# Two-layer transformer trunk: spatial gating, dense FFN, retention and mixture of experts

A Trainium2 kernel in raw Bass, and a series of changes to it. Each change is traced through the code, then its result is given.

The SP queue streams weight units into rings of raw buffers: nine slots for the dense part and eleven for the experts. The scalar engine rounds each unit other than the modulation ones to a high part, the vector engine (or GpSimd for some blocks) subtracts to get a low part, and the tensor engine combines high and low parts in three matmuls. Modulation blocks are accumulated by the vector engine in two alternating slots of `acc` and summed over partitions by the tensor engine into bank 3; for the first four blocks the tensor engine's `row_sum` handles the second half and `add_row` adds it in. Eight experts run in hardware loops of 33 units, each gathering its tokens, running gate, up and down units, and scattering the result. Counting semaphores such as `raw_full`, `split_hi`, `units_dve`, `units_pe` and `acc_summed` order all engines.

## The inputs

The reference program's inputs, by name, type and shape:

~~~text
x: float32 [1, 256, 1024]
c: float32 [1, 1024]
positions: int32 [1, 256]
ada_w: float32 [2, 1024, 6144]
ada_b: float32 [2, 6144]
mix_norm_g: float32 [2, 1024]
ffn_norm_g: float32 [2, 1024]
sgu_w_in: float32 [1, 1024, 4096]
sgu_ln_g: float32 [1, 2048]
sgu_ln_b: float32 [1, 2048]
sgu_w_s: float32 [1, 8, 128, 128]
sgu_b_s: float32 [1, 8, 128]
sgu_w_out: float32 [1, 2048, 1024]
ffn_w_gate_up: float32 [1, 1024, 5632]
ffn_w_down: float32 [1, 2816, 1024]
ret_w_in: float32 [1, 1024, 6144]
ret_w_out: float32 [1, 2048, 1024]
moe_w_router: float32 [1, 1024, 8]
moe_b_router: float32 [1, 8]
moe_w_gate_up: float32 [1, 8, 1024, 5632]
moe_w_down: float32 [1, 8, 2816, 1024]
final_norm_g: float32 [1024]
~~~

## The kernel

This version passes the check below. Parts that the changes do not touch are left out, as marked.

~~~python
import concourse.bass as bass
from concourse import mybir
from contextlib import ExitStack
import numpy as np
P = 128
D_MODEL = 1024
SEQ = 256
NCH = SEQ // P
KT = D_MODEL // P
SGU = 2 * D_MODEL
HEADS, DK, DV = 4, 256, 512
RET_IN = 2 * HEADS * DK + 2 * HEADS * DV
FFN = ((8 * D_MODEL // 3 + 127) // 128) * 128
NE = 8
EPS = 1e-6
UNIT = 2048
STEPS = FFN // 256
FU = 3 * STEPS
DENSE_RING, MOE_RING, SPLIT_RING = 9, 11, 3
MAGIC = 1.5 * 2.0 ** 23
TWO_PI_HI, TWO_PI_MID = 6.28125, 0.0019350051879882812
TWO_PI_LO = 2 * np.pi - TWO_PI_HI - TWO_PI_MID
SIN_MAX = 3.1415925
def ffn_unit(kind, s):
    if kind == "D":
        return 3 * s + 6 if s <= STEPS - 3 else FU - STEPS + s
    return 2 * s + max(0, s - 2) + (kind == "B")
FFN_ORDER = sorted([(ffn_unit(k, s), k, s) for k in "ABD" for s in range(STEPS)])
FFN_ADA = {("A", 1): 20, ("B", 1): 21, ("A", 2): 22, **{("B", s): 21 + s for s in range(2, STEPS)}}
W_SGU_IN = 0
W_SGU_OUT = W_SGU_IN + 16
W_FFN = W_SGU_OUT + 8
W_RET_IN = W_FFN + FU
W_RET_OUT = W_RET_IN + 24
W_MOE = W_RET_OUT + 8
def dense_stream():
    out, a, w = [], 0, 0
    def ada(n):
        nonlocal a
        for _ in range(n):
            out.append(("A", a // 2, a % 2))
            a += 1
    def split(n):
        nonlocal w
        for _ in range(n):
            out.append(("W", w))
            w += 1
    ada(8)
    for _ in range(8):
        split(2)
        ada(1)
    for j in range(8):
        split(1)
        ada(int(j % 2 == 0))
    for _, k, s in FFN_ORDER:
        split(1)
        ada(int((k, s) in FFN_ADA))
    split(2)
    for b in range(1, 12):
        split(1)
        ada(int(b == 1))
        split(1)
        ada(1)
    for j in range(8):
        split(1)
        ada(int(j % 2 == 0))
    return out
STREAM = dense_stream()
N_DENSE = len(STREAM)
W_AT = {u[1]: n for n, u in enumerate(STREAM) if u[0] == "W"}
W_AT.update({W_MOE + u: N_DENSE + u for u in range(3)})
A_AT = {2 * u[1] + u[2]: n for n, u in enumerate(STREAM) if u[0] == "A"}
SLOT_ORDER = [(N_DENSE + i) % DENSE_RING for i in range(DENSE_RING)] + [9, 10]
SPATIAL_BANKS = [(5, 6), (5, 6), (0, 1), (5, 6)]
POOL_BLOCKS = (1, 2, 3, 4, 8, 9, 10, 11)
BLOCK_BANKS = [(0, 1), (2, 4)]
ADA_BANK = 3
def trunk(nc, t, out):
    f32, f32r, i32, u32 = mybir.dt.float32, mybir.dt.float32r, mybir.dt.int32, mybir.dt.uint32
    ALU, ACT, AX = mybir.AluOpType, mybir.ActivationFunctionType, mybir.AxisListType
    ctx = ExitStack()
    with ctx:
        base = nc.sbuf_base if not callable(nc.sbuf_base) else nc.sbuf_base()
        base = (base + 63) // 64 * 64
        def at(name, shape, dt, off):
            return nc.alloc_sbuf_tensor_at(name, [P, *shape], dt, offset=base + off)
        def sem(name):
            return ctx.enter_context(nc.semaphore(name))
        KB = 1024
        RAW0, HI0, LO0 = 0, 88 * KB, 112 * KB
# ... lines 91 to 100 left out
        a_lo = at("a_lo", [2, 2, SEQ], f32r, ATL0)
        acc = at("acc", [2, 512], f32, E0)
        acc0 = at("acc0", [2, 512], f32, E0 + 4 * KB)
        gate1 = at("gate1", [D_MODEL], f32, E0 + 8 * KB)
# ... lines 105 to 136 left out
        def little(name, shape, dt=f32):
            n = int(np.prod(shape)) * 4
            small[0] += (-small[0]) % 32
            r = at(name, shape, dt, small[0])
            small[0] += n
            return r
# ... lines 143 to 172 left out
        bank = [ctx.enter_context(nc.psum_tensor(f"bank{i}", [P, 512], f32)) for i in range(8)]
# ... lines 174 to 200 left out
        T_DENSE = 8 + STEPS + 8
        T_SGU, T_FFN, T_RET = 0, 8, 8 + STEPS
        def rhs(tile, kk, n0, n1, width):
            return tile[:, kk * width + n0:kk * width + n1]
        block = ctx.enter_context(nc.Block())
        @block.sync
        def _(sp):
            def ada_source(k, half):
                layer, b = divmod(k, 12)
                return columns(t["ada_w"][layer], b, half)
            def columns(w, b, half):
                return w.rearrange("(p k) n -> p k n", p=P)[:, 4 * half:4 * half + 4, 512 * b:512 * b + 512]
            def rows(w, j):
                return w[256 * j:256 * j + 256, :].rearrange("(k p) n -> p k n", p=P)
# ... lines 215 to 225 left out
            sp.dma_start(vecs[:, 32:40], t["c"].rearrange("a (p k) -> p (a k)", p=P)).then_inc(s_vec, 16)
            sp.dma_start(cst[:], t["consts"].rearrange("p (k n) -> p k n", k=4)).then_inc(s_cst, 16)
            for n, unit in enumerate(STREAM):
                slot_n, full = raw[n % DENSE_RING], raw_full[n % DENSE_RING]
                if DENSE_RING <= n < DENSE_RING + 8:
                    sp.wait_ge(acc_summed, (n - DENSE_RING) // 2 + 1)
                elif n >= DENSE_RING:
                    sp.wait_ge(units_dve, n - DENSE_RING + 1)
                if unit[0] == "A":
                    _, k, half = unit
# ... lines 236 to 273 left out
            def expert_load(e, u, kind, s):
                gu = t["moe_w_gate_up"][0][bass.ds(e, 1)].rearrange("a k n -> (a k) n")
                dn = t["moe_w_down"][0][bass.ds(e, 1)].rearrange("a k n -> (a k) n")
                k = SLOT_ORDER[u % MOE_RING]
                ffn_load(raw[k], gu, dn, kind, s, raw_full[k])
            for u, kind, s in FFN_ORDER[:MOE_RING]:
                if u < DENSE_RING:
                    sp.wait_ge(units_dve, N_DENSE + u - DENSE_RING + 1)
                elif u == DENSE_RING:
                    sp.wait_ge(mod_ready, 24)
                    sp.wait_ge(x_ready, 6)
                expert_load(0, u, kind, s)
            with sp.Fori(0, NE - 1) as e:
                for u, kind, s in FFN_ORDER[MOE_RING:]:
                    sp.wait_ge(units_dve, e * FU + (N_DENSE + u - MOE_RING + 1))
                    expert_load(e, u, kind, s)
                for u, kind, s in FFN_ORDER[:MOE_RING]:
                    sp.wait_ge(units_dve, e * FU + (N_DENSE + FU + u - MOE_RING + 1))
                    expert_load(e + 1, u, kind, s)
            for u, kind, s in FFN_ORDER[MOE_RING:]:
                sp.wait_ge(units_dve, (NE - 1) * FU + N_DENSE + u - MOE_RING + 1)
                expert_load(NE - 1, u, kind, s)
            sp.wait_ge(slots_ready, 1)
            n_most = sp.value_load(most_i[0:1, 0:1], min_val=0, max_val=SEQ)
            with sp.If(n_most > P):
                with sp.Fori(0, NE) as e:
                    for u, kind, s in FFN_ORDER:
                        sp.wait_ge(units_dve, e * FU + (NE * FU + N_DENSE + u - MOE_RING + 1))
                        expert_load(e, u, kind, s)
            sp.wait_ge(x_ready, 7)
            sp.dma_start(fin_g[:], t["final_norm_g"].rearrange("(a n) -> a n", a=1).to_broadcast([P, D_MODEL])) \
                .then_inc(s_fing, 16)
            for c in range(NCH):
                sp.wait_ge(fin_ready, c + 1)
                sp.dma_start(out[0, P * c:P * c + P, :], yacc[:, c, :]).then_inc(s_out, 16)
            sp.wait_ge(s_out, 16 * NCH)
        def raw_times(n):
            return 16 * (n // DENSE_RING + 1)
        def moe_raw_times(k, u, experts):
            before = sum(1 for n in range(N_DENSE) if n % DENSE_RING == k) if k < DENSE_RING else 0
            return experts * (16 * FU // MOE_RING) + 16 * (before + u // MOE_RING + 1)
        @block.scalar
        def _(act):
            copy = ACT.Copy
            roots = [0]
            def take_root(c0, c1):
                act.wait_ge(var_ready, roots[0] + 1)
                nc.scalar.activation(root[:, c0:c1], rstd[:, c0:c1], ACT.Sqrt).then_inc(root_ready, 1)
                roots[0] += 1
            def split(w):
                n = W_AT[w]
                act.wait_ge(raw_full[n % DENSE_RING], raw_times(n))
                if w >= SPLIT_RING:
                    act.wait_ge(units_pe, w - SPLIT_RING + 1)
                nc.scalar.activation(hi[w % SPLIT_RING][:], raw[n % DENSE_RING][:], copy).then_inc(split_hi, 1)
            def moe_split(u, e_units, experts):
                k, w = SLOT_ORDER[u % MOE_RING], W_MOE + u
                act.wait_ge(raw_full[k], moe_raw_times(k, u, experts))
                act.wait_ge(units_pe, e_units + (w - SPLIT_RING + 1))
                nc.scalar.activation(hi[w % SPLIT_RING][:], raw[k][:], copy).then_inc(split_hi, 1)
# ... lines 334 to 340 left out
            def norm_hi(k, c):
                for half in range(2):
                    act.wait_ge(val_ready, 4 * k + 2 * c + half + 1)
                    nc.scalar.activation(h_hi[:, 4 * half:4 * half + 4, P * c:P * c + P],
                                         val_t[:, 4 * half:4 * half + 4, P * c:P * c + P], copy).then_inc(h_hi_ready, 1)
            tables = [0]
            def root_table():
                nc.scalar.activation(warm[:, tables[0]:tables[0] + 1], ones[:, 0:1], ACT.Sqrt)
                tables[0] += 1
# ... lines 350 to 359 left out
            def down_hi(i, psum, free):
                act.wait_ge(t_done, i + 1)
                if free is not None:
                    act.wait_ge(units_pe, free)
                nc.scalar.activation(a_hi[:, (i - T_SGU) % 2, :, :], psum[:].rearrange("p (k n) -> p k n", k=2),
                                     copy).then_inc(at_hi, 1)
            act.wait_ge(s_vec, 80)
            nc.scalar.activation(sc[:], vecs[:, 32:40], ACT.Silu).then_inc(sc_ready, 1)
            act.wait_ge(s_cst, 16)
            root_table()
            for c in range(NCH):
                squares(0, c)
                take_root(c, c + 1)
            def gating_gelu(b):
                act.wait_ge(units_pe, W_SGU_IN + 2 * b + 2)
                for c in range(NCH):
                    dst = (v_sb if b < 4 else u_sb)[:, c, 512 * (b % 4):512 * (b % 4) + 512]
                    nc.scalar.activation(dst, bank[BLOCK_BANKS[b % 2][c]][:], ACT.Gelu_apprx_tanh).then_inc(gelu_done, 1)
# ... lines 378 to 407 left out
            def ffn_hi(s, units, t0, parity, chunks):
                act.wait_ge(t_done, t0 + (s + 1))
                act.wait_ge(units_pe, units + (ffn_unit("D", s - 2) + 1 if s >= 2 else 0))
                n = P * chunks
                nc.scalar.activation(a_hi[:, parity, :, 0:n], bank[2][:, 0:2 * n].rearrange("p (k n) -> p k n", k=2),
                                     copy).then_inc(at_hi, 1)
# ... lines 414 to 426 left out
            def qk_copy(b):
                for c in range(NCH):
                    act.wait_ge(qk_tr, 2 * b + c + 1)
                    dst = (q_t if b < 2 else k_t)[:, 4 * (b % 2):4 * (b % 2) + 4, P * c:P * c + P]
                    nc.scalar.activation(dst, bank[5 + c][:].rearrange("p (k n) -> p k n", k=4),
                                         copy).then_inc(qk_ready, 1)
            def ret_v(b):
                act.wait_ge(units_pe, W_RET_IN + 2 * b + 2)
                for c in range(NCH):
                    nc.scalar.activation(rv[:, c, 512 * (b - 4):512 * (b - 4) + 512], bank[BLOCK_BANKS[b % 2][c]][:],
                                         copy).then_inc(ret_act, 1)
# ... lines 438 to 479 left out
            def gathered_hi(n):
                for half in range(2):
                    kts = slice(4 * half, 4 * half + 4)
                    act.wait_ge(gval_ready, n * 2 + (half - 1))
                    nc.scalar.activation(h_hi[:, kts, 0:P], gval[:, kts, :], copy).then_inc(g_hi_ready, 1)
            def take_output(units):
                act.wait_ge(units_pe, units + W_MOE)
                for half in range(2):
                    nc.scalar.activation(y_hi[:, 512 * half:512 * half + 512], bank[4 + half][:], copy).then_inc(y_out, 1)
# ... lines 489 to 534 left out
        def _(pool):
            nc.gpsimd.memset(acc0[:, :, :], 0.0).then_inc(acc0_zero, 1)
            def load_ln_rows(j):
                for i, name in enumerate(("sgu_ln_g", "sgu_ln_b")):
                    pool.dma_start(ln_rows[:, j % 2, i, :], t[name][0:1, 512 * j:512 * j + 512]
                                   .to_broadcast([P, 512])).then_inc(ln_full[j % 2], 16)
# ... lines 541 to 558 left out
            def split(w):
                n = W_AT[w]
                pool.wait_ge(units_dve, n)
                pool.wait_ge(split_hi, w + 1)
                pool.wait_ge(units_pe, w - SPLIT_RING + 1)
                nc.gpsimd.tensor_tensor(lo[w % SPLIT_RING][:], raw[n % DENSE_RING][:],
                                        hi[w % SPLIT_RING][:].bitcast(f32), ALU.subtract).then_inc(units_dve, 1)
            pool.wait_ge(y_blk, 4)
            pool.dma_start(trig[:, 0, 0, :], t["inv_freq"].to_broadcast([P, P])).then_inc(s_invf, 16)
# ... lines 568 to 580 left out
        def _(dve):
            seq = [0]
            def link(ins):
                seq[0] += 1
                ins.then_inc(dve_seq, 1)
                dve.wait_ge(dve_seq, seq[0])
            V = nc.vector
            roots = [0]
            def rsqrt(src, c0, c1, scale):
                var, r, s = rstd[:, c0:c1], root[:, c0:c1], step_t[:, c0:c1]
                V.tensor_scalar(var, src, scale, EPS, ALU.mult, ALU.add).then_inc(var_ready, 1)
                roots[0] += 1
                dve.wait_ge(root_ready, roots[0])
                link(V.reciprocal(r, r))
                link(V.tensor_tensor(s, r, r, ALU.mult))
                link(V.tensor_tensor(s, s, var, ALU.mult))
                link(V.tensor_scalar(s, s, -0.5, 1.5, ALU.mult, ALU.add))
                link(V.tensor_tensor(var, r, s, ALU.mult))
            def split(w):
                n = W_AT[w]
                dve.wait_ge(split_hi, w + 1)
                if w >= SPLIT_RING:
                    dve.wait_ge(units_pe, w - SPLIT_RING + 1)
                V.tensor_tensor(lo[w % SPLIT_RING][:], raw[n % DENSE_RING][:], hi[w % SPLIT_RING][:].bitcast(f32),
                                ALU.subtract).then_inc(units_dve, 1)
            chain = [None, None]
            def ada(i):
                n = A_AT[i]
                k, half = divmod(i, 2)
                dve.wait_ge(raw_full[n % DENSE_RING], raw_times(n))
                if half == 0:
                    dve.wait_ge(acc0_full[k % 2], 16 * (k // 2 + 1))
                    if k >= 2:
                        dve.wait_ge(acc_summed, k - 1)
                for kk in range(4):
                    for side in range(2):
                        cols = slice(256 * side, 256 * side + 256)
                        a, first = acc[:, k % 2, cols], half == 0 and kk == 0
                        if not first:
                            dve.wait_ge(*chain[side])
                        ins = V.scalar_tensor_tensor(
                            out=a, in0=raw[n % DENSE_RING][:, 512 * kk + 256 * side:512 * kk + 256 * side + 256],
                            scalar=sc[:, 4 * half + kk:4 * half + kk + 1],
                            in1=acc0[:, k % 2, cols] if first else a, op0=ALU.mult, op1=ALU.add)
                        if side == 1 and first:
                            ins.then_inc(acc0_used, 1)
                            chain[side] = (acc0_used, k + 1)
                        elif side == 1 and kk == 3 and k >= 4:
                            ins.then_inc(units_dve, 1)
                            chain[side] = (units_dve, n + 1)
                        else:
                            seq[0] += 1
                            ins.then_inc(dve_seq, 1)
                            chain[side] = (dve_seq, seq[0])
            def add_row(k):
                dve.wait_ge(row_summed, k + 1)
                dve.wait_ge(*chain[0])
                dve.wait_ge(*chain[1])
                V.tensor_tensor(acc[0:1, k % 2, :], acc[0:1, k % 2, :], bank[k % 3][0:1, :], ALU.add) \
                    .then_inc(units_dve, 2)
            def mod(k):
                dve.wait_ge(acc_summed, k + 1)
                layer, b = divmod(k, 12)
                part, half = divmod(b, 2)
                if part in (2, 5):
                    dst, src = (gate1 if part == 2 else gate2)[:, 512 * half:512 * half + 512], bank[ADA_BANK][:]
                else:
                    i = {0: 0, 1: 1, 3: 2, 4: 3}[part]
                    rows = slice(64 * half, 64 * half + 64)
                    dst, src = mods[rows, layer, i, :], bank[ADA_BANK][rows, 0:KT]
                V.tensor_copy(dst, src).then_inc(mod_ready, 1)
            def normalize(k, c):
                dve.wait_ge(ss_ready, 2 * k + c + 1)
                rsqrt(ssq[:, c:c + 1], c, c + 1, 1.0 / D_MODEL)
                V.tensor_scalar(xn[:, c, :], x_sb[:, c, :], rstd[:, c:c + 1], None, ALU.mult).then_inc(xn_ready, 1)
            def norm_scale(k):
                layer, second = divmod(k, 2)
                dve.wait_ge(mod_ready, 12 * layer + (4 if not second else 10))
                dve.wait_ge(s_vec, 80)
                link(V.tensor_scalar(mulv[:], mods[:, layer, 2 * second + 1, :], 1.0, None, ALU.add))
                link(V.tensor_tensor(mulv[:], mulv[:], vecs[:, 8 * k:8 * k + 8], ALU.mult))
            def norm_values(k, c):
                layer, second = divmod(k, 2)
                for half in range(2):
                    j = 2 * c + half
                    dve.wait_ge(tr_ready, 4 * k + j + 1)
                    for q in range(4):
                        kt = 4 * half + q
                        last = V.tensor_scalar(val_t[:, kt, P * c:P * c + P], bank[4 + j][:, P * q:P * q + P],
                                               mulv[:, kt:kt + 1], mods[:, layer, 2 * second, kt:kt + 1],
                                               ALU.mult, ALU.add)
                    last.then_inc(val_ready, 1)
                if k < 3:
                    for half in range(2):
                        dve.wait_ge(h_hi_ready, 4 * k + 2 * c + half + 1)
                        at4 = (slice(None), slice(4 * half, 4 * half + 4), slice(P * c, P * c + P))
                        V.tensor_tensor(h_lo[at4], val_t[at4], h_hi[at4].bitcast(f32), ALU.subtract).then_inc(h_ready, 1)
            def residual_norm(k, gate, units, w):
                norm_scale(k)
                dve.wait_ge(first_chunk, k)
                add_output(gate, 0)
                normalize(k, 0)
                if w is not None:
                    norm_values(k, 0)
                dve.wait_ge(units_pe, units)
                add_output(gate, 1)
                if w is None:
                    norm_values(k, 0)
                normalize(k, 1)
                norm_values(k, 1)
                if w is not None:
                    dve.wait_ge(units_dve, W_AT[w + 1] + 1)
            def down_lo(i, psum):
                dve.wait_ge(at_hi, i + 1)
                V.tensor_tensor(a_lo[:, i % 2, :, :], psum[:].rearrange("p (k n) -> p k n", k=2),
                                a_hi[:, i % 2, :, :].bitcast(f32), ALU.subtract).then_inc(at_ready, 1)
            def add_output(gate, c):
                for half in range(2):
                    cols = slice(512 * half, 512 * half + 512)
                    y = out_tmp[:, 2 * c + half, :]
                    link(V.tensor_tensor(y, bank[4 + 2 * c + half][:], gate[:, cols], ALU.mult))
                    last = V.tensor_tensor(x_sb[:, c, cols], x_sb[:, c, cols], y, ALU.add)
                last.then_inc(x_ready, 1)
            dve.wait_ge(sc_ready, 1)
            for k in range(4):
                ada(2 * k)
                add_row(k)
                if k == 3:
                    mod(2)
                    split(W_SGU_IN)
                elif k:
                    mod(k - 1)
                    normalize(0, k - 1)
            mod(3)
            norm_scale(0)
            norm_values(0, 0)
            split(W_SGU_IN + 1)
            norm_values(0, 1)
            ada(8)
            def gating_out(j):
                dve.wait_ge(fv_done, j + 1)
                dve.wait_ge(gelu_done, 8 + 2 * (j + 1))
                for c in range(NCH):
                    for g in range(2):
                        u = u_sb[:, c, 512 * j + 256 * g:512 * j + 256 * g + 256]
                        last = V.scalar_tensor_tensor(out=u, in0=bank[SPATIAL_BANKS[j][c]][:, 256 * g:256 * g + 256],
                                                      scalar=bs_t[:, 2 * j + g:2 * j + g + 1], in1=u,
                                                      op0=ALU.add, op1=ALU.mult)
                last.then_inc(y_blk, 1)
            for b in range(1, 8):
                split(W_SGU_IN + 2 * b)
                split(W_SGU_IN + 2 * b + 1)
                ada(8 + b)
                if b == 3:
                    dve.wait_ge(ws_tr, 1)
                    V.tensor_copy(bs_t[:], bank[7][:, 0:8])
                    V.tensor_copy(ws_t[:, 0:4, :], bank[5][:].rearrange("p (g n) -> p g n", g=4)).then_inc(ws_ready, 1)
                    V.tensor_copy(ws_t[:, 4:8, :], bank[6][:].rearrange("p (g n) -> p g n", g=4)).then_inc(ws_ready, 1)
                if b % 2 and b > 1:
                    mod(4 + b // 2 - 1)
                if b - 1 < 4:
                    for c in range(NCH):
# ... lines 743 to 754 left out
            split(W_SGU_OUT)
            ada(16)
            split(W_SGU_OUT + 1)
            for j in range(1, 4):
# ... lines 759 to 773 left out
            def ffn_act(s, silu0, tile, chunks):
                for c in range(chunks):
                    dve.wait_ge(silu_done, silu0 + (chunks * s + c + 1))
                    b = c if chunks == 2 else s % 2
                    last = V.tensor_tensor(tile[:, s % 2, c, :], tile[:, s % 2, c, :], bank[b][:, 256:512], ALU.mult)
                last.then_inc(act_ready, 1)
            def ffn_lo(s, t0, parity, chunks):
                dve.wait_ge(at_hi, t0 + (s + 1))
                n = P * chunks
                V.tensor_tensor(a_lo[:, parity, :, 0:n], bank[2][:, 0:2 * n].rearrange("p (k n) -> p k n", k=2),
                                a_hi[:, parity, :, 0:n].bitcast(f32), ALU.subtract).then_inc(at_ready, 1)
# ... lines 785 to 821 left out
            def rotate(b):
                dve.wait_ge(units_pe, W_RET_IN + 2 * b + 2)
                for c in range(NCH):
# ... lines 825 to 834 left out
                    link(V.tensor_tensor(r2, t2, cos, ALU.mult))
                    V.tensor_tensor(r2, r2, rope_tmp[:, :, :], ALU.add).then_inc(rope_done, 1)
                    dve.wait_ge(rope_done, 2 * b + c + 1)
            def score(h):
# ... lines 839 to 859 left out
            for b in range(1, 12):
# ... lines 861 to 879 left out
                if b in POOL_BLOCKS:
                    dve.wait_ge(units_dve, W_AT[W_RET_IN + 2 * b + 1] + 1)
                    ada(32 + b)
            split(W_RET_OUT)
# ... lines 884 to 912 left out
            link(ins)
            V.tensor_tensor(m_sel[:, :, :], oh[:, 0, :, :], oh[:, 1, :, :], ALU.add).then_inc(sel_ready, 1)
            dve.wait_ge(exp_done, 1)
            link(V.tensor_scalar(wts[:, :, 2], wts[:, :, 1], 1.0, None, ALU.add))
# ... lines 917 to 932 left out
            def moe_split(u, units):
                k, w = SLOT_ORDER[u % MOE_RING], W_MOE + u
                dve.wait_ge(split_hi, units + (w + 1))
                dve.wait_ge(units_pe, units + (w - SPLIT_RING + 1))
                V.tensor_tensor(lo[w % SPLIT_RING][:], raw[k][:], hi[w % SPLIT_RING][:].bitcast(f32),
                                ALU.subtract).then_inc(units_dve, 1)
            def pick_tokens(e):
                for c in range(NCH):
                    last = V.tensor_scalar(pick[:, c, :], iota, slot[:, c, bass.ds(e, 1)], None, ALU.is_equal)
                last.then_inc(pick_ready, 1)
            def gathered_values(n):
                for half in range(2):
                    dve.wait_ge(gathered, n * 2 + (half - 1))
                    for kt in range(4 * half, 4 * half + 4):
                        last = V.tensor_scalar(gval[:, kt, :], bank[6 + half][:, P * (kt % 4):P * (kt % 4) + P],
                                               mulv[:, kt:kt + 1], mods[:, 1, 2, kt:kt + 1], ALU.mult, ALU.add)
                    last.then_inc(gval_ready, 1)
            def gathered_lo(n):
                for half in range(2):
                    kts = slice(4 * half, 4 * half + 4)
                    dve.wait_ge(g_hi_ready, n * 2 + (half - 1))
                    V.tensor_tensor(h_lo[:, kts, 0:P], gval[:, kts, :], h_hi[:, kts, 0:P].bitcast(f32),
                                    ALU.subtract).then_inc(g_ready, 1)
            def scatter_add(n, c, col, b):
                dve.wait_ge(scattered, n)
                for half in range(2):
                    cols = slice(512 * half, 512 * half + 512)
                    last = V.scalar_tensor_tensor(out=yacc[:, c, cols], in0=bank[b + half][:],
                                                  scalar=gates[:, c, bass.ds(col, 1)], in1=yacc[:, c, cols],
                                                  op0=ALU.mult, op1=ALU.add)
                last.then_inc(yacc_done, 1)
                dve.wait_ge(yacc_done, n)
            def output_lo(n):
                dve.wait_ge(y_out, n * 2)
                for half in range(2):
                    cols = slice(512 * half, 512 * half + 512)
                    last = V.tensor_tensor(y_lo[:, cols], bank[4 + half][:], y_hi[:, cols].bitcast(f32), ALU.subtract)
                last.then_inc(y_split, 1)
            def expert(e, units, steps, one, turn, final):
                for u, kind, s in FFN_ORDER:
                    if u >= 3:
                        moe_split(u, units)
                    if u in (3, 5):
                        c = (u - 3) // 2
                        scatter_add(turn * NCH + (c + 1), c, e, 6)
                    if u == 25:
                        dve.wait_ge(pick_tr, one + 1)
                        pick_tokens(e + 1)
                    if u == 30:
                        dve.wait_ge(g_ready, turn * 2 + 2)
                        gathered_values(turn + 2)
                    for s2 in range(STEPS):
                        if u == ffn_unit("B", s2) + 2:
                            ffn_act(s2, steps + NCH * STEPS, mact, 1)
                            if s2 >= 1:
                                ffn_lo(s2 - 1, steps + T_DENSE, (s2 - 1) % 2, 1)
                    if u == ffn_unit("B", STEPS - 1) + 2:
                        gathered_lo(turn + 2)
                ffn_lo(STEPS - 1, steps + T_DENSE, (STEPS - 1) % 2, 1)
                if not final:
                    moe_split(0, units + FU)
                    moe_split(1, units + FU)
                output_lo(turn + 2)
                if not final:
                    moe_split(2, units + FU)
            def last_scatter(n):
                scatter_add(n + 1, 0, NE, 6)
                scatter_add(n + 2, 1, NE, 4)
# ... lines 1001 to 1011 left out
                V.tensor_scalar(slot[:, :, :], slot[:, :, :], float(P), None, ALU.subtract).then_inc(slots_ready, 1)
                dve.wait_ge(slots_ready, 2)
                pick_tokens(0)
                gathered_values(NE + 2)
                gathered_lo(NE + 2)
                for u in range(3):
                    moe_split(u, NE * FU)
                output_lo(NE + 2)
                with dve.Fori(0, NE - 1) as e:
                    expert(e, e * FU + NE * FU, e * STEPS + NE * STEPS, e + NE, e + NE + 1, False)
                expert(NE - 1, (2 * NE - 1) * FU, (2 * NE - 1) * STEPS, 2 * NE - 1, 2 * NE, True)
                last_scatter(NCH * (2 * NE + 1))
            for c in range(NCH):
                link(V.tensor_tensor(yacc[:, c, :], yacc[:, c, :], gate2[:], ALU.mult))
                V.tensor_tensor(x_sb[:, c, :], x_sb[:, c, :], yacc[:, c, :], ALU.add).then_inc(x_ready, 1)
            dve.wait_ge(s_fing, 16)
            for c in range(NCH):
                dve.wait_ge(ss_ready, 8 + c + 1)
                rsqrt(ssq[:, c:c + 1], c, c + 1, 1.0 / D_MODEL)
                V.scalar_tensor_tensor(out=yacc[:, c, :], in0=x_sb[:, c, :], scalar=rstd[:, c:c + 1], in1=fin_g[:],
                                       op0=ALU.mult, op1=ALU.mult).then_inc(fin_ready, 1)
        @block.tensor
        def _(pe):
            mm, tr = nc.tensor.matmul, nc.tensor.transpose
            def in_part(w, half, b, c):
                wh, wl = hi[w % SPLIT_RING], lo[w % SPLIT_RING]
                for kk in range(4):
                    kt = 4 * half + kk
                    ah, al = h_hi[:, kt, P * c:P * c + P], h_lo[:, kt, P * c:P * c + P]
                    cols = slice(512 * kk, 512 * kk + 512)
                    mm(bank[b][:], ah, wh[:, cols], start=kt == 0, stop=False)
                    mm(bank[b][:], ah, wl[:, cols], start=False, stop=False)
                    last = mm(bank[b][:], al, wh[:, cols], start=False, stop=kt == KT - 1)
                return last
            def in_unit(w, half, banks, chunks):
                for c in range(chunks):
                    last = in_part(w, half, banks[c], c)
                last.then_inc(units_pe, 1)
            def down_part(w, parity, first, final, c):
                wh, wl = hi[w % SPLIT_RING], lo[w % SPLIT_RING]
                for kk in range(2):
                    ah, al = (a[:, parity, kk, P * c:P * c + P] for a in (a_hi, a_lo))
                    for half in range(2):
                        o = bank[4 + 2 * c + half][:]
                        cols = slice(1024 * kk + 512 * half, 1024 * kk + 512 * half + 512)
                        mm(o, ah, wh[:, cols], start=first and kk == 0, stop=False)
                        mm(o, ah, wl[:, cols], start=False, stop=False)
                        last = mm(o, al, wh[:, cols], start=False, stop=final and kk == 1)
                return last
            def down_unit(w, parity, first, final, chunks):
                for c in range(chunks):
                    last = down_part(w, parity, first, final, c)
                last.then_inc(units_pe, 1)
# ... lines 1065 to 1071 left out
            def first_block(k, w, banks):
                if k:
                    norm_transposes(k, 0)
                for c in range(NCH):
                    pe.wait_ge(h_ready, 4 * k + 2 * c + 2)
                    for half in range(2):
# ... lines 1078 to 1080 left out
                        if c == 1:
                            last.then_inc(units_pe, 1)
                        elif half == 0 and k:
                            norm_transposes(k, 1)
            def unit_here(w):
                pe.wait_ge(units_dve, W_AT[w] + 1)
            def tile_of(a, c, kt):
                return a[:, c, :].rearrange("p (q k) -> p k q", k=KT)[:, kt, :]
            def norm_transposes(k, c):
                for j in (2 * c, 2 * c + 1):
                    half = j % 2
                    pe.wait_ge(xn_ready, 2 * k + c + 1)
                    for q in range(4):
                        kt = 4 * half + q
                        last = tr(bank[4 + j][:, P * q:P * q + P], tile_of(xn, c, kt), ident)
                    last.then_inc(tr_ready, 1)
            def ada_sum(k):
                pe.wait_ge(units_dve, A_AT[2 * k + 1] + 1)
                if k:
                    pe.wait_ge(mod_ready, k)
                a = acc[:, k % 2, :]
                if (k % 12) // 2 in (2, 5):
                    mm(bank[ADA_BANK][:], ones, a, start=True, stop=True).then_inc(acc_summed, 1)
                else:
                    rows = slice(64 * (k % 2), 64 * (k % 2) + 64)
                    cols = a.rearrange("p (q k) -> p k q", k=KT)
                    for kt in range(KT):
                        last = mm(bank[ADA_BANK][rows, kt:kt + 1], cols[:, kt, :], ones[:, 0:1], start=True, stop=True)
                    last.then_inc(acc_summed, 1)
            def row_sum(k):
                n = A_AT[2 * k + 1]
                pe.wait_ge(raw_full[n % DENSE_RING], raw_times(n))
                b = bank[k % 3]
                if k == 3:
                    pe.wait_ge(units_dve, 2)
                for kk in range(4):
                    last = mm(b[0:1, :], sc[:, 4 + kk:5 + kk], raw[n % DENSE_RING][:, 512 * kk:512 * kk + 512],
                              start=kk == 0, stop=kk == 3)
                last.then_inc(row_summed, 1)
            pe.wait_ge(sc_ready, 1)
            for k in range(4):
                row_sum(k)
                if k == 0:
                    pe.wait_ge(s_cst, 16)
                else:
                    ada_sum(k - 1)
            norm_transposes(0, 0)
            ada_sum(3)
            norm_transposes(0, 1)
            def weights_transposed():
                pe.wait_ge(ws_masked, 1)
                tr(bank[7][:, 0:8], bs_rows[0:8, :], ident[0:8, 0:8])
                for g in range(8):
                    last = tr(bank[5 + g // 4][:, P * (g % 4):P * (g % 4) + P], ws_raw[:, g, :], ident)
                last.then_inc(ws_tr, 1)
            def spatial(j):
                pe.wait_ge(v_ready, j + 1)
                pe.wait_ge(ws_ready, 2)
                if j == 2:
                    pe.wait_ge(gelu_done, 14)
                elif j:
                    pe.wait_ge(y_blk, j if j == 1 else 2)
                for c in range(NCH):
                    for g in range(2):
                        last = mm(bank[SPATIAL_BANKS[j][c]][:, 256 * g:256 * g + 256], ws_t[:, 2 * j + g, :],
                                  v_sb[:, c, 512 * j + 256 * g:512 * j + 256 * g + 256], start=True, stop=True)
                last.then_inc(fv_done, 1)
            first_block(0, W_SGU_IN, BLOCK_BANKS[0])
            weights_transposed()
            for b in range(1, 8):
                if b >= 2:
                    pe.wait_ge(gelu_done, 2 * (b - 1))
                for half in range(2):
                    w = W_SGU_IN + 2 * b + half
                    unit_here(w)
                    in_unit(w, half, BLOCK_BANKS[b % 2], NCH)
                    if half == 0 and b % 2 == 0 and b:
                        ada_sum(4 + b // 2 - 1)
                if b >= 6:
                    spatial(b - 6)
            spatial(2)
            ada_sum(7)
            spatial(3)
            def down_transposes(j, src, b):
                for kk in range(2):
                    for c in range(NCH):
                        n = SEQ * kk + P * c
                        last = tr(bank[b][:, n:n + P], src[:, c, 256 * j + P * kk:256 * j + P * kk + P], ident)
                last.then_inc(t_done, 1)
            def down_phase(w0, t0, src, ready, banks_read, sums):
# ... lines 1171 to 1190 left out
            def ffn_transposes(s, tile, chunks):
                for kk in range(2):
                    for c in range(chunks):
                        n = P * (chunks * kk + c)
                        last = tr(bank[2][:, n:n + P], tile[:, s % 2, c, P * kk:P * kk + P], ident)
                last.then_inc(t_done, 1)
# ... lines 1197 to 1285 left out
            def gather(n):
                pe.wait_ge(pick_ready, n)
                for kt in range(KT):
                    for c in range(NCH):
                        last = mm(bank[6 + kt // 4][:, P * (kt % 4):P * (kt % 4) + P], tile_of(xn, c, kt),
                                  pick[:, c, :], start=c == 0, stop=c == NCH - 1)
                    if kt % 4 == 3:
                        last.then_inc(gathered, 1)
            def scatter(c, b):
                for half in range(2):
                    cols = slice(512 * half, 512 * half + 512)
                    mm(bank[b + half][:], pick_t[:, c, :], y_hi[:, cols], start=True, stop=False)
                    last = mm(bank[b + half][:], pick_t[:, c, :], y_lo[:, cols], start=False, stop=True)
                last.then_inc(scattered, 1)
            def expert(units, steps, one, turn):
                for u, kind, s in FFN_ORDER:
# ... lines 1302 to 1306 left out
                    if kind == "D":
                        pe.wait_ge(at_ready, steps + (T_DENSE + s + 1))
                        if s == STEPS - 2:
                            pe.wait_ge(act_ready, steps + (STEPS + STEPS))
                            ffn_transposes(s + 1, mact, 1)
                    pe.wait_ge(units_dve, units + (N_DENSE + u + 1))
                    if kind == "D":
                        down_unit(w, s % 2, s == 0, s == STEPS - 1, 1)
                    else:
                        in_unit(w, int(kind == "B"), (s % 2,), 1)
                    if kind == "B" and s:
                        pe.wait_ge(act_ready, steps + (STEPS + s))
                        pe.wait_ge(at_ready, steps + (T_DENSE + s - 1))
                        ffn_transposes(s - 1, mact, 1)
                    if u == 1:
                        pe.wait_ge(y_split, turn + 1)
                        pe.wait_ge(pick_t_ready, one + 1)
                        scatter(0, 6)
                    if u == 3:
                        pe.wait_ge(yacc_done, turn * NCH + 1)
                        scatter(1, 6)
                    if u == 5:
                        for c in range(NCH):
                            last = tr(bank[3][:, P * c:P * c + P], pick[:, c, :], ident)
                        last.then_inc(pick_tr, 1)
                    if u == 27:
                        pe.wait_ge(yacc_done, turn * NCH + 2)
                        gather(turn + 2)
            def last_scatter(n, picks):
                pe.wait_ge(y_split, n)
                pe.wait_ge(pick_t_ready, picks)
                pe.wait_ge(gval_ready, 2 * n)
                scatter(0, 6)
                scatter(1, 4)
            gather(1)
            with pe.Fori(0, NE) as e:
                expert(e * FU, e * STEPS, e, e)
            last_scatter(NE + 1, NE + 1)
            n_most = pe.value_load(most_i[0:1, 0:1], min_val=0, max_val=SEQ)
            with pe.If(n_most > P):
                pe.wait_ge(yacc_done, NCH * (NE + 1))
# ... lines 1348 to 1351 left out
def constants():
    i = np.arange(P)
    cst = np.stack([np.eye(P), np.ones((P, P)), np.tile(i, (P, 1)), i[:, None] < i[None, :]], axis=1)
# ... lines 1355 to 1363 left out
_INS = ["x", "c", "positions", "ada_w", "ada_b", "mix_norm_g", "ffn_norm_g", "sgu_w_in", "sgu_ln_g", "sgu_ln_b",
        "sgu_w_s", "sgu_b_s", "sgu_w_out", "ffn_w_gate_up", "ffn_w_down", "ret_w_in", "ret_w_out", "moe_w_router",
        "moe_b_router", "moe_w_gate_up", "moe_w_down", "final_norm_g"]
def kernel(**inputs):
# ... lines 1368 to 1371 left out
    for name, a in [*((n, inputs[n]) for n in _INS), *constants().items()]:
        a = np.ascontiguousarray(a)
        arrays[f"in_{name}"] = a
        t[name] = nc.dram_tensor(f"in_{name}", a.shape, mybir.dt.from_np(a.dtype), kind="ExternalInput").ap()
    out = nc.dram_tensor("out", (1, SEQ, D_MODEL), mybir.dt.float32, kind="ExternalOutput").ap()
# ... lines 1377 to 1379 left out
~~~

## The check

Each version is built for the chip and then run in the instruction-level simulator with its race detector on. The run must end, and the outputs must be finite and agree with the reference within bounds. A version can fail by a data race (a PSUM bank conflict among them), a semaphore race, a deadlock, NaN or inf, wrong values, a read of memory that it has not written, or a refusal by the build. The simulator fills memory that was never written with NaN and refuses most reads of bytes that still belong to an earlier tile.

## Change 1, to the kernel above

~~~diff
--- before.py
+++ after.py
@@ -72,6 +72,7 @@
 A_AT = {2 * u[1] + u[2]: n for n, u in enumerate(STREAM) if u[0] == "A"}
 SLOT_ORDER = [(N_DENSE + i) % DENSE_RING for i in range(DENSE_RING)] + [9, 10]
 SPATIAL_BANKS = [(5, 6), (5, 6), (0, 1), (5, 6)]
+ROW_BLOCKS = (0, 2)
 POOL_BLOCKS = (1, 2, 3, 4, 8, 9, 10, 11)
 BLOCK_BANKS = [(0, 1), (2, 4)]
 ADA_BANK = 3
@@ -604,6 +605,7 @@
                 V.tensor_tensor(lo[w % SPLIT_RING][:], raw[n % DENSE_RING][:], hi[w % SPLIT_RING][:].bitcast(f32),
                                 ALU.subtract).then_inc(units_dve, 1)
             chain = [None, None]
+            early = [0]
             def ada(i):
                 n = A_AT[i]
                 k, half = divmod(i, 2)
@@ -625,18 +627,19 @@
                         if side == 1 and first:
                             ins.then_inc(acc0_used, 1)
                             chain[side] = (acc0_used, k + 1)
-                        elif side == 1 and kk == 3 and k >= 4:
+                        elif side == 1 and kk == 3 and k not in ROW_BLOCKS:
                             ins.then_inc(units_dve, 1)
-                            chain[side] = (units_dve, n + 1)
+                            early[0] += k < 4
+                            chain[side] = (units_dve, early[0] if k < 4 else n + 1)
                         else:
                             seq[0] += 1
                             ins.then_inc(dve_seq, 1)
                             chain[side] = (dve_seq, seq[0])
             def add_row(k):
-                dve.wait_ge(row_summed, k + 1)
+                dve.wait_ge(row_summed, k // 2 + 1)
                 dve.wait_ge(*chain[0])
                 dve.wait_ge(*chain[1])
-                V.tensor_tensor(acc[0:1, k % 2, :], acc[0:1, k % 2, :], bank[k % 3][0:1, :], ALU.add) \
+                V.tensor_tensor(acc[0:1, k % 2, :], acc[0:1, k % 2, :], bank[k][0:1, :], ALU.add) \
                     .then_inc(units_dve, 2)
             def mod(k):
                 dve.wait_ge(acc_summed, k + 1)
@@ -702,15 +705,20 @@
                     last = V.tensor_tensor(x_sb[:, c, cols], x_sb[:, c, cols], y, ALU.add)
                 last.then_inc(x_ready, 1)
             dve.wait_ge(sc_ready, 1)
-            for k in range(4):
-                ada(2 * k)
-                add_row(k)
-                if k == 3:
-                    mod(2)
-                    split(W_SGU_IN)
-                elif k:
-                    mod(k - 1)
-                    normalize(0, k - 1)
+            ada(0)
+            normalize(0, 0)
+            ada(2)
+            add_row(0)
+            ada(3)
+            mod(0)
+            ada(4)
+            normalize(0, 1)
+            mod(1)
+            ada(6)
+            add_row(2)
+            ada(7)
+            mod(2)
+            split(W_SGU_IN)
             mod(3)
             norm_scale(0)
             norm_values(0, 0)
@@ -1024,10 +1032,10 @@
             for c in range(NCH):
                 link(V.tensor_tensor(yacc[:, c, :], yacc[:, c, :], gate2[:], ALU.mult))
                 V.tensor_tensor(x_sb[:, c, :], x_sb[:, c, :], yacc[:, c, :], ALU.add).then_inc(x_ready, 1)
-            dve.wait_ge(s_fing, 16)
             for c in range(NCH):
                 dve.wait_ge(ss_ready, 8 + c + 1)
                 rsqrt(ssq[:, c:c + 1], c, c + 1, 1.0 / D_MODEL)
+                dve.wait_ge(s_fing, 16)
                 V.scalar_tensor_tensor(out=yacc[:, c, :], in0=x_sb[:, c, :], scalar=rstd[:, c:c + 1], in1=fin_g[:],
                                        op0=ALU.mult, op1=ALU.mult).then_inc(fin_ready, 1)
         @block.tensor
@@ -1110,23 +1118,21 @@
             def row_sum(k):
                 n = A_AT[2 * k + 1]
                 pe.wait_ge(raw_full[n % DENSE_RING], raw_times(n))
-                b = bank[k % 3]
-                if k == 3:
-                    pe.wait_ge(units_dve, 2)
+                b = bank[k]
                 for kk in range(4):
                     last = mm(b[0:1, :], sc[:, 4 + kk:5 + kk], raw[n % DENSE_RING][:, 512 * kk:512 * kk + 512],
                               start=kk == 0, stop=kk == 3)
                 last.then_inc(row_summed, 1)
             pe.wait_ge(sc_ready, 1)
-            for k in range(4):
-                row_sum(k)
-                if k == 0:
-                    pe.wait_ge(s_cst, 16)
-                else:
-                    ada_sum(k - 1)
+            row_sum(0)
+            pe.wait_ge(s_cst, 16)
+            ada_sum(0)
+            ada_sum(1)
+            row_sum(2)
             norm_transposes(0, 0)
+            ada_sum(2)
+            norm_transposes(0, 1)
             ada_sum(3)
-            norm_transposes(0, 1)
             def weights_transposed():
                 pe.wait_ge(ws_masked, 1)
                 tr(bank[7][:, 0:8], bs_rows[0:8, :], ident[0:8, 0:8])
~~~

The change limits tensor-engine row sums to blocks 0 and 2, has `ada` accumulate blocks 1 and 3 entirely, reorders both engines' openings, and moves the `s_fing` wait into the final loop. Two things are to be checked: whether every `units_dve` threshold that `ada` stores in `chain` is reached only by the write it stands for, and whether `add_row(2)` reads `bank[2]` only after `row_sum(2)`.

`early[0]` moves only in `ada`, by `early[0] += k < 4`, while `add_row` issues `.then_inc(units_dve, 2)` and leaves it alone. In vector order the semaphore reaches 1 with `ada(2)`, 3 with `add_row(0)`, 4 with `ada(3)`, 5 with `ada(6)` and 7 with `add_row(2)`. The stored thresholds for those three `ada` calls are 1, 2 and 3.

The last side-1 write of `ada(6)` updates `acc[:, 1, 256:512]` and lifts the count from 4 to 5, yet its entry is 3. `ada(7)` reads that range at `kk == 0`, side 1, behind `dve.wait_ge(*chain[side])`, which has been satisfied since `add_row(0)`. The `chain[0]` wait covers only the side-0 write before it. This read of `acc` races. Two instructions stand between, and the VectorE page of the Trainium skill found that one removes staleness in the cases it measured, so the broken rule is the detector's.

`row_sum` runs for 0 and 2 only, and `add_row(2)` waits for `row_summed` at 2. The `bank[2]` read is ordered.

Verdict: it fails with a data race.

Result: the version failed with a data race.

~~~text
RaceCondition: Single-core race (core 0)
READ(acc_71) without proper synchronization with prior op WRITE(acc_71) which is DVE instruction #57, but this READ is only synchronized with DVE instructions through #56.
Prior Instruction I-2860 : DVE TensorScalarPtr wait:S[dve_seq]>=42 out=[dt.float32@acc_71_set+768:[[1024, 128], [1, 256]]] in=[dt.float32@raw6_55_set+1792:[[2048, 128], [1, 256]], dt.float32@sc_106_set+3:[[8, 128], [1, 1]], dt.float32@acc_71_set+768:[[1024, 128], [1, 256]]] op0=AluOpType.mult reverse0=False op1=AluOpType.add reverse1=False apply_transpose=False is_tensor_scalar_addr=False is_scalar_tensor_tensor=True is_tensor_tensor_scan=False negate_second_output=False  update:S[units_dve]++1
[cut]
~~~

## Change 2, to the kernel above

~~~diff
--- before.py
+++ after.py
@@ -72,6 +72,7 @@
 A_AT = {2 * u[1] + u[2]: n for n, u in enumerate(STREAM) if u[0] == "A"}
 SLOT_ORDER = [(N_DENSE + i) % DENSE_RING for i in range(DENSE_RING)] + [9, 10]
 SPATIAL_BANKS = [(5, 6), (5, 6), (0, 1), (5, 6)]
+ROW_BLOCKS = (0, 2)
 POOL_BLOCKS = (1, 2, 3, 4, 8, 9, 10, 11)
 BLOCK_BANKS = [(0, 1), (2, 4)]
 ADA_BANK = 3
@@ -604,6 +605,7 @@
                 V.tensor_tensor(lo[w % SPLIT_RING][:], raw[n % DENSE_RING][:], hi[w % SPLIT_RING][:].bitcast(f32),
                                 ALU.subtract).then_inc(units_dve, 1)
             chain = [None, None]
+            early = [0]
             def ada(i):
                 n = A_AT[i]
                 k, half = divmod(i, 2)
@@ -625,19 +627,21 @@
                         if side == 1 and first:
                             ins.then_inc(acc0_used, 1)
                             chain[side] = (acc0_used, k + 1)
-                        elif side == 1 and kk == 3 and k >= 4:
+                        elif side == 1 and kk == 3 and k not in ROW_BLOCKS:
                             ins.then_inc(units_dve, 1)
-                            chain[side] = (units_dve, n + 1)
+                            early[0] += k < 4
+                            chain[side] = (units_dve, early[0] if k < 4 else n + 1)
                         else:
                             seq[0] += 1
                             ins.then_inc(dve_seq, 1)
                             chain[side] = (dve_seq, seq[0])
             def add_row(k):
-                dve.wait_ge(row_summed, k + 1)
+                dve.wait_ge(row_summed, k // 2 + 1)
                 dve.wait_ge(*chain[0])
                 dve.wait_ge(*chain[1])
-                V.tensor_tensor(acc[0:1, k % 2, :], acc[0:1, k % 2, :], bank[k % 3][0:1, :], ALU.add) \
+                V.tensor_tensor(acc[0:1, k % 2, :], acc[0:1, k % 2, :], bank[k][0:1, :], ALU.add) \
                     .then_inc(units_dve, 2)
+                early[0] += 2
             def mod(k):
                 dve.wait_ge(acc_summed, k + 1)
                 layer, b = divmod(k, 12)
@@ -702,15 +706,20 @@
                     last = V.tensor_tensor(x_sb[:, c, cols], x_sb[:, c, cols], y, ALU.add)
                 last.then_inc(x_ready, 1)
             dve.wait_ge(sc_ready, 1)
-            for k in range(4):
-                ada(2 * k)
-                add_row(k)
-                if k == 3:
-                    mod(2)
-                    split(W_SGU_IN)
-                elif k:
-                    mod(k - 1)
-                    normalize(0, k - 1)
+            ada(0)
+            normalize(0, 0)
+            ada(2)
+            ada(3)
+            add_row(0)
+            mod(0)
+            ada(4)
+            normalize(0, 1)
+            mod(1)
+            ada(6)
+            add_row(2)
+            ada(7)
+            mod(2)
+            split(W_SGU_IN)
             mod(3)
             norm_scale(0)
             norm_values(0, 0)
@@ -1024,10 +1033,10 @@
             for c in range(NCH):
                 link(V.tensor_tensor(yacc[:, c, :], yacc[:, c, :], gate2[:], ALU.mult))
                 V.tensor_tensor(x_sb[:, c, :], x_sb[:, c, :], yacc[:, c, :], ALU.add).then_inc(x_ready, 1)
-            dve.wait_ge(s_fing, 16)
             for c in range(NCH):
                 dve.wait_ge(ss_ready, 8 + c + 1)
                 rsqrt(ssq[:, c:c + 1], c, c + 1, 1.0 / D_MODEL)
+                dve.wait_ge(s_fing, 16)
                 V.scalar_tensor_tensor(out=yacc[:, c, :], in0=x_sb[:, c, :], scalar=rstd[:, c:c + 1], in1=fin_g[:],
                                        op0=ALU.mult, op1=ALU.mult).then_inc(fin_ready, 1)
         @block.tensor
@@ -1110,23 +1119,21 @@
             def row_sum(k):
                 n = A_AT[2 * k + 1]
                 pe.wait_ge(raw_full[n % DENSE_RING], raw_times(n))
-                b = bank[k % 3]
-                if k == 3:
-                    pe.wait_ge(units_dve, 2)
+                b = bank[k]
                 for kk in range(4):
                     last = mm(b[0:1, :], sc[:, 4 + kk:5 + kk], raw[n % DENSE_RING][:, 512 * kk:512 * kk + 512],
                               start=kk == 0, stop=kk == 3)
                 last.then_inc(row_summed, 1)
             pe.wait_ge(sc_ready, 1)
-            for k in range(4):
-                row_sum(k)
-                if k == 0:
-                    pe.wait_ge(s_cst, 16)
-                else:
-                    ada_sum(k - 1)
+            row_sum(0)
+            pe.wait_ge(s_cst, 16)
+            ada_sum(0)
+            ada_sum(1)
+            row_sum(2)
             norm_transposes(0, 0)
+            ada_sum(2)
+            norm_transposes(0, 1)
             ada_sum(3)
-            norm_transposes(0, 1)
             def weights_transposed():
                 pe.wait_ge(ws_masked, 1)
                 tr(bank[7][:, 0:8], bs_rows[0:8, :], ident[0:8, 0:8])
~~~

The change limits row sums to blocks 0 and 2, accumulates the other early blocks in `ada`, counts early `units_dve` increments in `early`, and runs `ada(3)` ahead of `add_row(0)`. Two things are to be checked: whether the `units_dve` count that `ada_sum(0)` awaits implies `add_row(0)` has finished, and whether the thresholds stored in `chain` match the increments actually issued.

`ada_sum(0)` runs `pe.wait_ge(units_dve, A_AT[2 * k + 1] + 1)`; `A_AT[1]` is 1, so the tensor engine waits for 2. `ada(2)` and `ada(3)` belong to block 1, outside `ROW_BLOCKS`, and each raises `units_dve` by 1 at `kk == 3`, side 1. Both stand ahead of `add_row(0)`, so the count is 2 before `add_row(0)` starts; its own increment makes it 4.

At 2 the tensor engine begins reading `acc[:, 0, :]`, while `add_row(0)` still has to rewrite `acc[0:1, 0, :]`. The `row_summed` wait in `add_row(0)` covers `row_sum(0)`, not the `ada_sum(0)` matmuls issued after it. Nothing orders that write against those reads: a data race on `acc`. When the matmuls read first, block 0 lacks the half computed by `row_sum(0)`, so a chip is harmed too.

In `chain`, `early` takes 1, 2, 4, 5, 7 and 8, exactly the semaphore's values. `ada(3)` waits for 1, `add_row(0)` for 2, `ada(7)` for 5, each naming its own write. The thresholds hold; the count for `ada_sum(0)` does not.

Verdict: it fails with a data race.

Result: the version failed with a data race.

~~~text
RaceCondition: Single-core race (core 0)
WRITE(acc_71) without proper synchronization with prior op READ(acc_71) which is PE instruction #5, but this WRITE is only synchronized with PE instructions through #4.
Prior Instruction I-5652 :  PE Matmult wait:S[units_dve]>=2 out=[dt.float32@bank3_set:[[512, 64], [1, 1]]] in=[dt.float32@cst_104_set+128:[[512, 128], [1, 1]], dt.float32@acc_71_set:[[1024, 128], [8, 64]]] start_tensor_calc=True stop_tensor_calc=True tile_size=(128, 64) tile_position=(0, 0) 
Current Instruction I-2808 : DVE TensorTensor out=[dt.float32@acc_71_set:[[1024, 1], [1, 512]]] in=[dt.float32@acc_71_set:[[1024, 1], [1, 512]], dt.float32@bank0_set:[[512, 1], [1, 512]]] op=AluOpType.add  update:S[units_dve]+=2
~~~

## Change 3, to the kernel above

~~~diff
--- before.py
+++ after.py
@@ -72,6 +72,7 @@
 A_AT = {2 * u[1] + u[2]: n for n, u in enumerate(STREAM) if u[0] == "A"}
 SLOT_ORDER = [(N_DENSE + i) % DENSE_RING for i in range(DENSE_RING)] + [9, 10]
 SPATIAL_BANKS = [(5, 6), (5, 6), (0, 1), (5, 6)]
+ROW_BLOCKS = (0, 2)
 POOL_BLOCKS = (1, 2, 3, 4, 8, 9, 10, 11)
 BLOCK_BANKS = [(0, 1), (2, 4)]
 ADA_BANK = 3
@@ -604,6 +605,7 @@
                 V.tensor_tensor(lo[w % SPLIT_RING][:], raw[n % DENSE_RING][:], hi[w % SPLIT_RING][:].bitcast(f32),
                                 ALU.subtract).then_inc(units_dve, 1)
             chain = [None, None]
+            early = [0]
             def ada(i):
                 n = A_AT[i]
                 k, half = divmod(i, 2)
@@ -625,19 +627,21 @@
                         if side == 1 and first:
                             ins.then_inc(acc0_used, 1)
                             chain[side] = (acc0_used, k + 1)
-                        elif side == 1 and kk == 3 and k >= 4:
+                        elif side == 1 and kk == 3 and k not in ROW_BLOCKS:
                             ins.then_inc(units_dve, 1)
-                            chain[side] = (units_dve, n + 1)
+                            early[0] += k < 4
+                            chain[side] = (units_dve, early[0] if k < 4 else n + 1)
                         else:
                             seq[0] += 1
                             ins.then_inc(dve_seq, 1)
                             chain[side] = (dve_seq, seq[0])
             def add_row(k):
-                dve.wait_ge(row_summed, k + 1)
+                dve.wait_ge(row_summed, k // 2 + 1)
                 dve.wait_ge(*chain[0])
                 dve.wait_ge(*chain[1])
-                V.tensor_tensor(acc[0:1, k % 2, :], acc[0:1, k % 2, :], bank[k % 3][0:1, :], ALU.add) \
+                V.tensor_tensor(acc[0:1, k % 2, :], acc[0:1, k % 2, :], bank[k][0:1, :], ALU.add) \
                     .then_inc(units_dve, 2)
+                early[0] += 2
             def mod(k):
                 dve.wait_ge(acc_summed, k + 1)
                 layer, b = divmod(k, 12)
@@ -702,15 +706,20 @@
                     last = V.tensor_tensor(x_sb[:, c, cols], x_sb[:, c, cols], y, ALU.add)
                 last.then_inc(x_ready, 1)
             dve.wait_ge(sc_ready, 1)
-            for k in range(4):
-                ada(2 * k)
-                add_row(k)
-                if k == 3:
-                    mod(2)
-                    split(W_SGU_IN)
-                elif k:
-                    mod(k - 1)
-                    normalize(0, k - 1)
+            ada(0)
+            normalize(0, 0)
+            ada(2)
+            add_row(0)
+            ada(3)
+            mod(0)
+            ada(4)
+            normalize(0, 1)
+            mod(1)
+            ada(6)
+            add_row(2)
+            ada(7)
+            mod(2)
+            split(W_SGU_IN)
             mod(3)
             norm_scale(0)
             norm_values(0, 0)
@@ -975,10 +984,10 @@
                     if u in (3, 5):
                         c = (u - 3) // 2
                         scatter_add(turn * NCH + (c + 1), c, e, 6)
-                    if u == 25:
+                    if u == 21:
                         dve.wait_ge(pick_tr, one + 1)
                         pick_tokens(e + 1)
-                    if u == 30:
+                    if u == 27:
                         dve.wait_ge(g_ready, turn * 2 + 2)
                         gathered_values(turn + 2)
                     for s2 in range(STEPS):
@@ -1024,7 +1033,6 @@
             for c in range(NCH):
                 link(V.tensor_tensor(yacc[:, c, :], yacc[:, c, :], gate2[:], ALU.mult))
                 V.tensor_tensor(x_sb[:, c, :], x_sb[:, c, :], yacc[:, c, :], ALU.add).then_inc(x_ready, 1)
-            dve.wait_ge(s_fing, 16)
             for c in range(NCH):
                 dve.wait_ge(ss_ready, 8 + c + 1)
                 rsqrt(ssq[:, c:c + 1], c, c + 1, 1.0 / D_MODEL)
@@ -1110,23 +1118,21 @@
             def row_sum(k):
                 n = A_AT[2 * k + 1]
                 pe.wait_ge(raw_full[n % DENSE_RING], raw_times(n))
-                b = bank[k % 3]
-                if k == 3:
-                    pe.wait_ge(units_dve, 2)
+                b = bank[k]
                 for kk in range(4):
                     last = mm(b[0:1, :], sc[:, 4 + kk:5 + kk], raw[n % DENSE_RING][:, 512 * kk:512 * kk + 512],
                               start=kk == 0, stop=kk == 3)
                 last.then_inc(row_summed, 1)
             pe.wait_ge(sc_ready, 1)
-            for k in range(4):
-                row_sum(k)
-                if k == 0:
-                    pe.wait_ge(s_cst, 16)
-                else:
-                    ada_sum(k - 1)
+            row_sum(0)
+            pe.wait_ge(s_cst, 16)
+            ada_sum(0)
+            ada_sum(1)
+            row_sum(2)
             norm_transposes(0, 0)
+            ada_sum(2)
+            norm_transposes(0, 1)
             ada_sum(3)
-            norm_transposes(0, 1)
             def weights_transposed():
                 pe.wait_ge(ws_masked, 1)
                 tr(bank[7][:, 0:8], bs_rows[0:8, :], ident[0:8, 0:8])
@@ -1329,7 +1335,7 @@
                         for c in range(NCH):
                             last = tr(bank[3][:, P * c:P * c + P], pick[:, c, :], ident)
                         last.then_inc(pick_tr, 1)
-                    if u == 27:
+                    if u == 24:
                         pe.wait_ge(yacc_done, turn * NCH + 2)
                         gather(turn + 2)
             def last_scatter(n, picks):
~~~

The change limits row sums to blocks 0 and 2, reorders the opening, moves `pick_tokens`, `gather` and `gathered_values` to earlier expert units, and removes the vector engine's `s_fing` wait. Two things are to be checked: whether `gather` at unit 24 finds `pick` and its banks ready without a circular wait, and whether the final read of `fin_g` is ordered after its load.

`gather(turn + 2)` at unit 24 follows `pe.wait_ge(units_dve, units + (N_DENSE + u + 1))` for that unit, so the vector engine has completed `moe_split(24)`, issued after `pick_tokens(e + 1)` at 21. The `pick_tr` wait there is fed by the tensor engine's unit 5. Banks 6 and 7 are released by `yacc_done` at `turn * NCH + 2`, raised by the `scatter_add` at unit 5. The vector engine blocks on `gathered` only at unit 27. Every need of `gather` precedes that point, so no circle closes.

`fin_g` is written by the SP load that ends in `.then_inc(s_fing, 16)`, issued after `sp.wait_ge(x_ready, 7)`. Its reader is the last loop's `in1=fin_g[:]`. With `dve.wait_ge(s_fing, 16)` deleted, that read is preceded by `ss_ready` and, inside `rsqrt`, by `root_ready` and `dve_seq`. The load raises none of these. The DMA page of the Trainium skill makes the full completion count the only sign that data has landed. The read of `fin_g` therefore races with the load, on a chip as well.

Verdict: it fails with a data race.

Result: the version failed with a data race.

~~~text
RaceCondition: Single-core race (core 0)
READ(fin_g_95) without proper synchronization with prior op WRITE(fin_g_95) that updates s_fing to 16, but this READ only waited on s_fing >= 0. The prior op is SDMA packets on HWDGE queue of SP (qSPDynamicHW) engines 0,1,2,3,4,5,6,7,8,9,10,11,12,13,14,15 (#437 on engine 0).
Prior Instruction I-1094 :  SP DMACopy wait:S[x_ready]>=7 out=[dt.float32@fin_g_95_set:[[1024, 128], [1, 1024]]] in=[dt.float32@in_final_norm_g_set:[[0, 128], [1, 1024]]] queue=qSPDynamicHW mode=Copy oob_is_err=True cce_op=AluOpType.bypass single_packet=False ant_dge_precooked=True  update:S[s_fing]+=16
[cut]
~~~

## Change 4, to the kernel above

~~~diff
--- before.py
+++ after.py
@@ -72,6 +72,7 @@
 A_AT = {2 * u[1] + u[2]: n for n, u in enumerate(STREAM) if u[0] == "A"}
 SLOT_ORDER = [(N_DENSE + i) % DENSE_RING for i in range(DENSE_RING)] + [9, 10]
 SPATIAL_BANKS = [(5, 6), (5, 6), (0, 1), (5, 6)]
+ROW_BLOCKS = (0, 2)
 POOL_BLOCKS = (1, 2, 3, 4, 8, 9, 10, 11)
 BLOCK_BANKS = [(0, 1), (2, 4)]
 ADA_BANK = 3
@@ -604,6 +605,7 @@
                 V.tensor_tensor(lo[w % SPLIT_RING][:], raw[n % DENSE_RING][:], hi[w % SPLIT_RING][:].bitcast(f32),
                                 ALU.subtract).then_inc(units_dve, 1)
             chain = [None, None]
+            early = [0]
             def ada(i):
                 n = A_AT[i]
                 k, half = divmod(i, 2)
@@ -625,19 +627,21 @@
                         if side == 1 and first:
                             ins.then_inc(acc0_used, 1)
                             chain[side] = (acc0_used, k + 1)
-                        elif side == 1 and kk == 3 and k >= 4:
+                        elif side == 1 and kk == 3 and k not in ROW_BLOCKS:
                             ins.then_inc(units_dve, 1)
-                            chain[side] = (units_dve, n + 1)
+                            early[0] += k < 4
+                            chain[side] = (units_dve, early[0] if k < 4 else n + 1)
                         else:
                             seq[0] += 1
                             ins.then_inc(dve_seq, 1)
                             chain[side] = (dve_seq, seq[0])
             def add_row(k):
-                dve.wait_ge(row_summed, k + 1)
+                dve.wait_ge(row_summed, k // 2 + 1)
                 dve.wait_ge(*chain[0])
                 dve.wait_ge(*chain[1])
-                V.tensor_tensor(acc[0:1, k % 2, :], acc[0:1, k % 2, :], bank[k % 3][0:1, :], ALU.add) \
+                V.tensor_tensor(acc[0:1, k % 2, :], acc[0:1, k % 2, :], bank[k][0:1, :], ALU.add) \
                     .then_inc(units_dve, 2)
+                early[0] += 2
             def mod(k):
                 dve.wait_ge(acc_summed, k + 1)
                 layer, b = divmod(k, 12)
@@ -702,15 +706,20 @@
                     last = V.tensor_tensor(x_sb[:, c, cols], x_sb[:, c, cols], y, ALU.add)
                 last.then_inc(x_ready, 1)
             dve.wait_ge(sc_ready, 1)
-            for k in range(4):
-                ada(2 * k)
-                add_row(k)
-                if k == 3:
-                    mod(2)
-                    split(W_SGU_IN)
-                elif k:
-                    mod(k - 1)
-                    normalize(0, k - 1)
+            ada(0)
+            normalize(0, 0)
+            ada(2)
+            add_row(0)
+            ada(3)
+            mod(0)
+            ada(4)
+            normalize(0, 1)
+            mod(1)
+            ada(6)
+            add_row(2)
+            ada(7)
+            mod(2)
+            split(W_SGU_IN)
             mod(3)
             norm_scale(0)
             norm_values(0, 0)
@@ -1024,10 +1033,10 @@
             for c in range(NCH):
                 link(V.tensor_tensor(yacc[:, c, :], yacc[:, c, :], gate2[:], ALU.mult))
                 V.tensor_tensor(x_sb[:, c, :], x_sb[:, c, :], yacc[:, c, :], ALU.add).then_inc(x_ready, 1)
-            dve.wait_ge(s_fing, 16)
             for c in range(NCH):
                 dve.wait_ge(ss_ready, 8 + c + 1)
                 rsqrt(ssq[:, c:c + 1], c, c + 1, 1.0 / D_MODEL)
+                dve.wait_ge(s_fing, 16)
                 V.scalar_tensor_tensor(out=yacc[:, c, :], in0=x_sb[:, c, :], scalar=rstd[:, c:c + 1], in1=fin_g[:],
                                        op0=ALU.mult, op1=ALU.mult).then_inc(fin_ready, 1)
         @block.tensor
@@ -1110,23 +1119,21 @@
             def row_sum(k):
                 n = A_AT[2 * k + 1]
                 pe.wait_ge(raw_full[n % DENSE_RING], raw_times(n))
-                b = bank[k % 3]
-                if k == 3:
-                    pe.wait_ge(units_dve, 2)
+                b = bank[k]
                 for kk in range(4):
                     last = mm(b[0:1, :], sc[:, 4 + kk:5 + kk], raw[n % DENSE_RING][:, 512 * kk:512 * kk + 512],
                               start=kk == 0, stop=kk == 3)
                 last.then_inc(row_summed, 1)
             pe.wait_ge(sc_ready, 1)
-            for k in range(4):
-                row_sum(k)
-                if k == 0:
-                    pe.wait_ge(s_cst, 16)
-                else:
-                    ada_sum(k - 1)
+            row_sum(0)
+            pe.wait_ge(s_cst, 16)
+            ada_sum(0)
+            ada_sum(1)
+            row_sum(2)
             norm_transposes(0, 0)
+            ada_sum(2)
+            norm_transposes(0, 1)
             ada_sum(3)
-            norm_transposes(0, 1)
             def weights_transposed():
                 pe.wait_ge(ws_masked, 1)
                 tr(bank[7][:, 0:8], bs_rows[0:8, :], ident[0:8, 0:8])
~~~

The change limits row sums to blocks 0 and 2, accumulates blocks 1 and 3 in `ada`, tracks early `units_dve` increments in `early`, and moves the `s_fing` wait into the final loop. Two things are to be checked: whether each `chain` threshold on `units_dve` is reached only by its own write, and whether each `ada_sum` passes its `units_dve` wait only once its block of `acc` is complete.

In vector order the early increments of `units_dve` are `ada(2)` +1, `add_row(0)` +2, `ada(3)` +1, `ada(6)` +1, `add_row(2)` +2 and `ada(7)` +1, giving 1, 3, 4, 5, 7, 8. `early[0] += k < 4` and `early[0] += 2` follow every one, so `chain[1]` stores 1, 4, 5 and 8. `add_row(0)` and `ada(3)` wait for 1, the first increment of all. `add_row(2)` and `ada(7)` wait for 5, and the count stands at 4 until the last write of `ada(6)`. Each threshold is reached only by its own write.

`ada_sum(k)` waits for 2, 4, 6 and 8. These are crossed by `add_row(0)` (1 to 3), `ada(3)` (3 to 4), `add_row(2)` (5 to 7) and `ada(7)` (7 to 8), each the last update of its block. The two `add_row` calls wait for `row_summed` at 1 and 2, which `row_sum(0)` and `row_sum(2)` raise. `ada(4)` and `ada(6)` reuse the `acc` slots only after `acc_summed` reaches 1 and 2. The moved `s_fing` wait still precedes each read of `fin_g`.

Verdict: it passes the check.

Result: the version passed the check.

## Change 5, on top of change 4

~~~diff
--- before.py
+++ after.py
@@ -984,10 +984,10 @@
                     if u in (3, 5):
                         c = (u - 3) // 2
                         scatter_add(turn * NCH + (c + 1), c, e, 6)
-                    if u == 25:
+                    if u == 21:
                         dve.wait_ge(pick_tr, one + 1)
                         pick_tokens(e + 1)
-                    if u == 30:
+                    if u == 27:
                         dve.wait_ge(g_ready, turn * 2 + 2)
                         gathered_values(turn + 2)
                     for s2 in range(STEPS):
@@ -1125,15 +1125,15 @@
                               start=kk == 0, stop=kk == 3)
                 last.then_inc(row_summed, 1)
             pe.wait_ge(sc_ready, 1)
-            row_sum(0)
-            pe.wait_ge(s_cst, 16)
-            ada_sum(0)
-            ada_sum(1)
-            row_sum(2)
+            for k in range(4):
+                row_sum(k)
+                if k == 0:
+                    pe.wait_ge(s_cst, 16)
+                else:
+                    ada_sum(k - 1)
             norm_transposes(0, 0)
-            ada_sum(2)
+            ada_sum(3)
             norm_transposes(0, 1)
-            ada_sum(3)
             def weights_transposed():
                 pe.wait_ge(ws_masked, 1)
                 tr(bank[7][:, 0:8], bs_rows[0:8, :], ident[0:8, 0:8])
~~~

The change moves `pick_tokens` and `gathered_values` to earlier vector-engine units, leaves `gather` at unit 27, and restores the tensor engine's opening loop of four `row_sum` calls. Two things are to be checked: whether `gathered_values` at unit 27 can wait on `gathered` without a circular wait, and whether the `row_summed` count that `add_row(2)` awaits implies `row_sum(2)` has finished.

Unit 27 is `D` step 7. There the tensor engine waits for `at_ready` at `T_DENSE + 8`, supplied by `ffn_lo(7)` at vector unit 25, and for the low part of unit 27, which `moe_split(27)` issues ahead of `gathered_values` in the same iteration. `gather` then needs `yacc_done` from vector unit 5 and `pick_ready` from `pick_tokens` at 21. All of these precede the vector engine's wait on `gathered`, so no circle closes.

`row_sum` now runs for 0, 1, 2 and 3, so `row_summed` reaches 2 with `row_sum(1)`, and that count alone does not cover `row_sum(2)`. But `mod(1)` stands before `add_row(2)` and waits for `acc_summed` at 2. That increment is `ada_sum(1)`'s, issued after `row_sum(2)`, and the TensorE page of the Trainium skill states that matmuls complete in program order. `bank[2]` is therefore full. `row_sum(3)` writes partition 0 of bank 3 after `ada_sum(1)` has waited for `mod(0)`; `mod(1)` reads rows 64 to 127, other quadrants of that bank, which two engines may access at the same time, and `ada_sum(2)` then overwrites rows 0 to 63 of the columns that `mod(2)` reads.

Verdict: it passes the check.

Result: the version passed the check.
